# A change to a kernel

A Trainium2 kernel in raw Bass. Each change is traced through the code before it is run; then its result is given, and at the end why.

## The inputs

From the reference program:

~~~python
D_MODEL = 1024
BATCH = 1
SEQ = 256
DEPTH = 2
GRID_W = 64
CTX_LEN = 256
NORM_EPS = 1e-6
ROPE_BASE = 10000.0
DEEPNORM_ALPHA = (2.0 * DEPTH) ** 0.25
DEEPNORM_BETA = (8.0 * DEPTH) ** -0.25
MLA_HEADS = 8
MLA_Q_LORA = 256
MLA_KV_LORA = 128
MLA_NOPE = 64
MLA_ROPE = 32
MLA_V = 64
MLA_SCALE = (MLA_NOPE + MLA_ROPE) ** -0.5
DN_HEADS = 8
DN_HEAD_DIM = 64
DN_WIDTH = DN_HEADS * DN_HEAD_DIM
DN_CONV = 5
DN_CHUNK = 64
GQA_HEADS = 8
GQA_KV_HEADS = 2
GQA_GROUP = GQA_HEADS // GQA_KV_HEADS
GQA_HEAD_DIM = 64
GQA_SCALE = GQA_HEAD_DIM ** -0.5
WINDOW = 128
Q_BLOCK = 128
N_EXPERTS = 64
TOP_K = 8
N_GROUPS = 8
TOPK_GROUPS = 4
EXPERT_DIM = 256
SHARED_DIM = 256
ROUTED_SCALE = 2.5
EXPERT_BLOCK = 128
IN_SIZES = (MLA_Q_LORA, MLA_KV_LORA, MLA_ROPE,
            3 * DN_WIDTH, 2 * DN_HEADS, 2 * DN_HEADS, DN_WIDTH,
            GQA_HEADS * GQA_HEAD_DIM, GQA_KV_HEADS * GQA_HEAD_DIM, GQA_KV_HEADS * GQA_HEAD_DIM,
            3 * D_MODEL)
D_IN = sum(IN_SIZES)
~~~

The reference program's inputs, by name, type and shape:

~~~text
x: float32 [1, 256, 1024]
c: float32 [1, 1024]
ctx: float32 [1, 256, 1024]
c_ctx: float32 [1024]
w_ada: float32 [2, 1024, 6144]
b_ada: float32 [2, 6144]
w_in: float32 [2, 1024, 6336]
mla_q_norm: float32 [2, 256]
mla_kv_norm: float32 [2, 128]
w_uq: float32 [2, 256, 768]
w_ukv: float32 [2, 128, 1024]
dn_conv: float32 [2, 5, 1536]
dn_a_log: float32 [2, 2, 8]
dn_dt_bias: float32 [2, 2, 8]
dn_norm: float32 [2, 64]
gqa_sink: float32 [2, 8]
w_o_mla: float32 [2, 512, 1024]
w_o_dn: float32 [2, 512, 1024]
w_o_gqa: float32 [2, 512, 1024]
w_out: float32 [2, 1024, 1024]
ln1_g: float32 [2, 1024]
ln1_b: float32 [2, 1024]
w_router: float32 [2, 1024, 64]
router_bias: float32 [2, 64]
w_exp_gate: float32 [2, 64, 1024, 256]
w_exp_up: float32 [2, 64, 1024, 256]
w_exp_down: float32 [2, 64, 256, 1024]
w_sh_gate: float32 [2, 1024, 256]
w_sh_up: float32 [2, 1024, 256]
w_sh_down: float32 [2, 256, 1024]
ln2_g: float32 [2, 1024]
ln2_b: float32 [2, 1024]
~~~

## The kernel

This version passes the check below. Parts that the changes do not touch are left out, as marked.

~~~python
from contextlib import ExitStack
import numpy as np
import concourse.bass as bass
from concourse import mybir
F32 = mybir.dt.float32
I32 = mybir.dt.int32
ALU = mybir.AluOpType
ACT = mybir.ActivationFunctionType
AX = mybir.AxisListType
P = 128
D = 1024
KT = D // P
# ... lines 13 to 15 left out
NT = T // P
# ... lines 17 to 20 left out
H = 8
# ... lines 22 to 30 left out
NE, TOPK, NG, TOPG = 64, 8, 8, 4
# ... lines 32 to 54 left out
def constants():
# ... lines 56 to 82 left out
        for f, nm in ((np.cos, "cos"), (np.sin, "sin")):
# ... lines 84 to 106 left out
    parts["rowsfix"] = np.tile(rows[None, :] - 1, (P, 1))
# ... lines 108 to 117 left out
        self.eng, self.sem, self.n = eng, sem, 0
# ... lines 119 to 123 left out
    def run(self, ins):
        self.add(ins)
        self.sync()
def trunk(nc, a, out, depth=DEPTH):
    with ExitStack() as ctx:
# ... lines 129 to 132 left out
        def sem(name):
            if name not in taken:
                taken[name] = shared[len(taken)]
            return taken[name]
# ... lines 137 to 152 left out
        PS = ctx.enter_context(nc.psum_tensor("PS", [P, 8, 512], F32))
# ... lines 154 to 157 left out
        def cst(name):
            o, n = CAT[name]
            return CB[:, o:o + n]
# ... lines 161 to 177 left out
        s_dve = own_sem("s_dve_chain")
# ... lines 179 to 231 left out
        SHARED_DOWN = CB[:, P:P + 2 * D].rearrange("p (k n) -> p k n", k=2)
# ... lines 233 to 243 left out
        later = {}
# ... lines 245 to 301 left out
        def stage_start():
            s_c, s_ct, s_cs, s_b, s_ps, s_ev, s_rt, s_mt, s_tp, s_te, s_ted = (
# ... lines 304 to 377 left out
        O_MLA, O_GQA, _ = OT
# ... lines 379 to 383 left out
        def stage_z(l, t0):
            s_ps, s_ea, s_ed = (sem(f"s_z_{x}") for x in ("ps", "ea", "ed"))
            s_g, s_ms, s_rt, s_cn, s_tp, s_te, s_pj, s_pe_, s_rq, s_hp, s_he = (
# ... lines 387 to 390 left out
            ss, rt = sm(384, 8), sm(392, 8)
# ... lines 392 to 503 left out
            def pe(e):
# ... lines 505 to 564 left out
                e.wait_ge(s_hp, 2 * len(jobs))
# ... lines 566 to 581 left out
        def stage_gqa(l, t0):
            s_sk, s_tp, s_te = (sem(f"s_gq_{x}") for x in ("sk", "tp", "te"))
            groups = [("k", t) for t in range(NT)] + [("q", t) for t in range(t0, NT)]
            def act(e, ch):
                e.dma_start(sm(0, H), a["gqa_sink"][l:l + 1, :].broadcast_to([P, H])).then_inc(s_sk, 16)
                for i, (kind, t) in enumerate(groups):
                    e.wait_ge(s_tp, i + 1)
                    if kind == "k":
                        e.activation(kT2[:, :, t * P:(t + 1) * P], PS[:, i % 4, 0:256].rearrange("p (g q) -> p g q", g=2), ACT.Copy).then_inc(s_te, 1)
                    else:
                        e.activation(qT[:, 0:4, t * P:(t + 1) * P], PS[:, i % 4, :].rearrange("p (g q) -> p g q", g=4), ACT.Copy, scale=GQA_SCALE).then_inc(s_te, 1)
# ... lines 593 to 602 left out
        def stage_attend(l, gqa, t0):
            nm = f"s_at{int(gqa)}_"
            s_sc, s_mx, s_ex, s_es, s_p, s_t, s_pt, s_pv, s_o = (sem(nm + x) for x in ("sc", "mx", "ex", "es", "p", "t", "pt", "pv", "o"))
# ... lines 606 to 614 left out
            s_ab, s_ap, s_ae, s_at, s_am = (sem(f"s_ada_{x}") for x in ("b", "p", "e", "t", "m"))
# ... lines 616 to 624 left out
            def pe(e):
                def scores(s):
                    t, hp = steps[s]
# ... lines 628 to 631 left out
                    if not gqa:
                        for j in range(2):
                            h = 2 * hp + j
                            e.matmul(PS[:, (2 * s + j) % 4, 0:nk], qT[0:QK, h, tile], kTm[0:QK, h, 0:nk], start=True, stop=True).then_inc(s_sc, 1)
                        return
                    for c in range(0, nk, 256):
                        for j in range(2):
                            r = slice(64 * j, 64 * j + 64)
                            m = e.matmul(PS[:, (2 * s + j) % 4, c:c + 256], qT[r, hp, tile], kT2[r, hp // 2, c:c + 256], start=True, stop=True)
                            if t < 2:
                                m.then_inc(s_sc, 1)
                    if t >= 2:
                        far = slice((5 - t) * P, (6 - t) * P)
                        for j in range(2):
                            e.matmul(PS[:, (2 * s + j) % 4, far], ident, cst(f"win{t - 2}")[:, far], start=False, stop=True, skip_group_check=True).then_inc(s_sc, 1)
# ... lines 647 to 655 left out
                def values(s):
                    t, hp = steps[s]
# ... lines 658 to 689 left out
            def act(e, ch):
                for s in range(n + late + 1):
# ... lines 692 to 703 left out
                    if 0 <= p < n:
                        nk = keys(p) // P
                        for j in range(2):
# ... lines 707 to 710 left out
                            e.activation(PT[:, i % 4, 0:nk, :], PS[:, 4 + j, 0:nk * P].rearrange("p (k q) -> p k q", k=nk), ACT.Copy).then_inc(s_pt, 1)
                    p = s - late - 1
                    if p >= 0:
                        t, hp = steps[p]
                        e.wait_ge(s_pv, 2 * p + 2)
                        e.activation(dst[:, hp, t * P:(t + 1) * P], PS[:, 6, 0:P], ACT.Copy).then_inc(s_o, 1)
# ... lines 717 to 726 left out
            def dve(e, ch):
# ... lines 728 to 730 left out
                for s in range(n + lag):
                    if s < n:
                        t, hp = steps[s]
                        nk = keys(s)
                        for j in range(2):
                            i = 2 * s + j
                            e.wait_ge(s_sc, i + 1)
# ... lines 738 to 742 left out
                        if gqa:
                            ch.sync()
                            ch.run(e.tensor_tensor(pair(nmx, s), pair(nmx, s), nsink[:, 2 * hp:2 * hp + 2], ALU.min))
                            e.tensor_tensor(pair(ds, s), pair(nmx, s), sink[:, 2 * hp:2 * hp + 2], ALU.add).then_inc(s_mx, 1)
# ... lines 747 to 793 left out
        def stage_dn_prep(l, t0):
            nm = f"s_dp_"
            s_w, s_zp, s_xc, s_cv, s_sl, s_tp, s_te, s_cw, s_ab, s_sq, s_ss, s_rt, s_sc, s_nrm, s_nrp, s_qp, s_qe, s_g, s_gp, s_ga, s_gb, s_gz, s_rv, s_bg, s_dz, s_m, s_cd, s_df, s_e = (
                sem(nm + x) for x in ("w", "zp", "xc", "cv", "sl", "tp", "te", "cw", "ab", "sq", "ss", "rt", "sc", "nrm", "nrp", "qp", "qe", "g", "gp", "ga", "gb", "gz", "rv", "bg", "dz", "m", "cd", "df", "e"))
# ... lines 798 to 804 left out
            rt, ss = sm(640, NT, 16), sm(912, NT, 16)
# ... lines 806 to 816 left out
            def act(e, ch):
# ... lines 818 to 830 left out
                def scalars():
                    e.wait_ge(s_gp, 1)
# ... lines 833 to 857 left out
                for m in range(12 + 2):
                    if m >= 2:
                        i = m - 2
                        e.wait_ge(s_tp, i + 1)
                        e.activation(DT[:, tiles_of(i), i * P:(i + 1) * P], PS[:, 2 + i % 2, :].rearrange("p (t c) -> p t c", t=NT)[:, tiles_of(i)], ACT.Copy).then_inc(s_te, 1)
# ... lines 863 to 873 left out
                    if m == 11:
                        e.wait_ge(s_ss, NT + 1)
                        e.activation(rt, ss, ACT.Sqrt).then_inc(s_rt, 1)
                    if m == 12:
                        for i, (t, which) in enumerate(turns):
                            e.wait_ge(s_qp, i + 1)
                            dst = (qTd, kTd)[which]
                            e.activation(dst[:, :, t * P:(t + 1) * P], PS[:, 4 + i % 2, :].rearrange("p (j q) -> p j q", j=4), ACT.Copy).then_inc(s_qe, 1)
# ... lines 882 to 885 left out
                    if m < 12:
# ... lines 887 to 891 left out
                        e.activation(XC[:, m % 2, segs(m), 2:2 + SEG], PS[:, m % 2, :].rearrange("p (s n) -> p s n", s=2)[:, segs(m)], ACT.Copy).then_inc(s_xc, 1)
            def dve(e, ch):
# ... lines 894 to 921 left out
                def differences():
                    e.wait_ge(s_cd, 1)
                    for u in range(2):
                        e.tensor_tensor(DD[:, :, u], PS[:, 4 + u, :].rearrange("p (q j n) -> p q j n", q=2, j=4), per_parity(gc[:, u, 0]), ALU.subtract).then_inc(s_df, 1)
# ... lines 926 to 928 left out
                def norms():
# ... lines 930 to 932 left out
                    e.sem_inc(s_sc, 1)
# ... lines 934 to 967 left out
            def pe(e):
# ... lines 969 to 974 left out
                def scalars():
# ... lines 976 to 982 left out
                    x.then_inc(s_gp, 1)
                def decays():
                    e.wait_ge(s_m, 1)
# ... lines 986 to 1028 left out
            def pool(e, ch):
# ... lines 1030 to 1034 left out
                m.then_inc(s_m, 1)
# ... lines 1036 to 1049 left out
                e.wait_ge(s_sc, 1)
# ... lines 1051 to 1058 left out
        def stage_dn_scan(l, t0):
            nm = f"s_ds_"
            (s_m, s_gc, s_df, s_e, s_fa, s_fm, s_dt, s_kk, s_kq, s_qk, s_a, s_n, s_n0, s_jm, s_vk, s_vb, s_kg, s_tk, s_tq,
             s_ws, s_t, s_wt, s_vn, s_kv, s_o1, s_o2, s_S, s_od, s_S2) = (sem(nm + x) for x in (
                 "m", "gc", "df", "e", "fa", "fm", "dt", "kk", "kq", "qk", "a", "n", "n0", "jm", "vk", "vb", "kg", "tk", "tq",
                 "ws", "t", "wt", "vn", "kv", "o1", "o2", "S", "od", "S2"))
            s_r, s_tr, s_tc, s_x, s_xm, s_y = ([sem(f"{nm}{x}{g}") for g in range(2)] for x in ("r", "tr", "tc", "x", "xm", "y"))
# ... lines 1066 to 1129 left out
            def pe(e):
                rev, blk = cst("rev"), cst("blk")
                quads = [(u, c, c if u == 0 else 1 - c) for u in range(2) for c in range(2)]
                def decays(s):
                    e.wait_ge(s_m, s + 1)
# ... lines 1135 to 1290 left out
            def act(e, ch):
# ... lines 1292 to 1320 left out
                def v_new(s, k):
                    e.wait_ge(s_wt, 2 * s + k + 1)
                    e.activation(VN, steps(0), ACT.Copy).then_inc(s_vn, 1)
                e.sem_inc(s_e, 2)
                turned_keys(0)
                for s in range(n):
# ... lines 1327 to 1338 left out
                    e.activation(VK.rearrange("p t h n -> p t (h n)"), PS[:, RT:RT + 2, :], ACT.Copy).then_inc(s_vk, 1)
# ... lines 1340 to 1351 left out
            def dve(e, ch):
                def differences(s):
                    e.wait_ge(s_gc, s + 1)
                    for u in range(2):
                        e.tensor_tensor(DD[:, :, u], PS[:, RT + u, :].rearrange("p (q j n) -> p q j n", q=2, j=4), per_parity(gc[:, u, s]), ALU.subtract).then_inc(s_df, 1)
# ... lines 1357 to 1377 left out
                def level_r(s, v, g):
                    e.wait_ge(s_y[g], 5 * s + v)
                    r = seconds(flat(R[s % 2][:, g]), v)
                    e.tensor_tensor(r, r, all_cols(of_set(XY[g], 32), v), ALU.subtract).then_inc(s_r[g], 1)
# ... lines 1382 to 1384 left out
                def values_left(s, k):
# ... lines 1386 to 1393 left out
                    e.tensor_tensor(v, v, VN.rearrange("p q j n -> p (q j n)"), ALU.subtract).then_inc(s_t, 1)
# ... lines 1395 to 1453 left out
            def pool(e, ch):
                def decay_columns(s):
                    for u in range(2):
                        m = e.tensor_tensor(DD[:, :, u], per_parity(g2[:, u, s]), cst("tri").rearrange("p (a b n) -> p a b n", a=1, b=1).broadcast_to([P, 2, 4, CH]), ALU.mult)
                    m.then_inc(s_m, 1)
# ... lines 1459 to 1490 left out
                e.sem_inc(s_m, 1)
# ... lines 1492 to 1531 left out
        def stage_merge(l, t0):
            nm = f"s_mg_"
            s_gp, s_sg, s_op, s_tm, s_mt, s_ld, s_yp, s_ye, s_var, s_std, s_nx, s_next, s_t1, s_u, s_tp, s_te, s_up = (
                sem(nm + x) for x in ("gp", "sg", "op", "tm", "mt", "ld", "yp", "ye", "var", "std", "nx", "next", "t1", "u", "tp", "te", "up"))
            s_ud = [sem(f"{nm}ud{i}") for i in range(2)]
            s_ln = sem(nm + "ln")
            s_nw, s_sum, s_sq, s_ss, s_rt, s_z, s_o, s_turned, s_dn, s_zn = (sem(f"s_do_{x}") for x in ("nw", "sum", "sq", "ss", "rt", "z", "o", "turned", "dn", "zn"))
            nw = sm(576, HD)
            ss, rt = sm(640, NT, H), sm(672, NT, H)
# ... lines 1541 to 1556 left out
            s_xl = sem(nm + "xl")
# ... lines 1558 to 1562 left out
            def pe(e):
# ... lines 1564 to 1569 left out
                for b in range(3):
                    for mt in range(0 if b else made, KT):
# ... lines 1572 to 1576 left out
                        if i >= KT:
                            e.wait_ge(s_sg, i - 1)
                        elif i >= 4:
                            e.wait_ge(s_sg, i - 3)
                        for k in range(KT):
                            m = e.matmul(PS[:, gate_bank(i), n1:T], w[:, k, (mt % 4) * P:(mt % 4 + 1) * P], UT[:, k, n1:T], start=k == 0, stop=k == KT - 1)
                        m.then_inc(s_gp, 1)
                        if mt % 4 == 3:
                            e.wait_ge(s_gp, i + 1 - made)
# ... lines 1586 to 1597 left out
                    for mt in range(KT):
# ... lines 1599 to 1601 left out
                        else:
                            e.wait_ge(s_sg, KT - 1 + i)
# ... lines 1604 to 1611 left out
                for ti in range(nt + 1):
                    if ti < nt:
                        t = tiles[ti]
                        for c in range(2):
# ... lines 1616 to 1618 left out
                            if i >= 4:
                                e.wait_ge(s_ye, i - 3)
                            for k in range(KT):
                                m = e.matmul(PS[:, 4 + i % 4, :], MT[:, k, t * P:(t + 1) * P], w[c][:, k, :], start=k == 0, stop=k == KT - 1)
                            m.then_inc(s_yp, 1)
                    if ti == nt:
                        e.wait_ge(s_yp, 2 * nt)
                        e.sem_inc(s_wfree, 1)
                        e.sem_inc(s_wfree, 1)
                        e.wait_ge(s_ye, 2 * nt - 2)
# ... lines 1629 to 1640 left out
            def act(e, ch):
# ... lines 1642 to 1651 left out
                for i in range(0, nt, 2):
                    e.wait_ge(s_ss, i // 2 + 1)
                    e.activation(rt[:, t0 + i:t0 + i + 2], ss[:, t0 + i:t0 + i + 2], ACT.Sqrt).then_inc(s_rt, 1)
                for i in range(made):
                    e.activation(gate_of(i), gate_of(i), ACT.Sigmoid).then_inc(s_sg, 1)
                for i in range(made, 3 * KT):
                    e.wait_ge(s_gp, i + 1 - made)
                    if i >= KT:
                        e.wait_ge(s_tm, i - KT + 1)
                    if i == made and more:
                        e.activation(gate_of(i)[:, 0:2 * P], gate_of(i)[:, 0:2 * P], ACT.Sigmoid)
                        e.activation(gate_of(i)[:, 2 * P:], PS[:, gate_bank(i), 2 * P:T], ACT.Sigmoid).then_inc(s_sg, 1)
                    else:
                        e.activation(gate_of(i), PS[:, gate_bank(i), n0:T], ACT.Sigmoid).then_inc(s_sg, 1)
# ... lines 1666 to 1670 left out
                    if i == KT - 1:
                        for j, t in enumerate(tiles):
                            e.wait_ge(s_turned, j + 1)
                            e.activation(O_DN[:, :, t * P:(t + 1) * P], PS[:, 4 + t, :].rearrange("p (j q) -> p j q", j=4), ACT.Copy).then_inc(s_dn, 1)
# ... lines 1675 to 1678 left out
                for i, t in enumerate(tiles):
                    root(e, i, s_var, s_std)
                    for g in range(2):
                        e.wait_ge(s_tp, 2 * i + g + 1)
                        e.activation(UT[:, 4 * g:4 * g + 4, t * P:(t + 1) * P],
                                     PS[:, (2 * i + g) % 4, :].rearrange("p (k q) -> p k q", k=4), ACT.Copy).then_inc(s_te, 1)
                    e.wait_ge(s_up, i + 1)
                    e.dma_start(u_d[t * P:(t + 1) * P, :], up[:, i % 2, :]).then_inc(s_ud[i % 2], 16)
            later["turned", l] = lambda e: e.wait_ge(s_te, 2 * nt)
# ... lines 1688 to 1699 left out
            def dve(e, ch):
# ... lines 1701 to 1726 left out
                for i in range(3 * KT):
                    mt = i % KT
                    e.wait_ge(s_op, i + 1)
                    e.wait_ge(s_sg, i + 1)
# ... lines 1731 to 1745 left out
                for ti, t in enumerate(tiles):
                    st, mv, rs = sm(0, 2, 6), sm(16 + 4 * ti, 2), sm(48 + ti, 1)
                    for c in range(2):
                        i = 2 * ti + c
                        e.wait_ge(s_yp, i + 1)
                        o = slice(c * 512, (c + 1) * 512)
                        e.tensor_tensor(ty[:, i % 2, :], PS[:, 4 + i % 4, :], GM[:, t // 2, 0, o], ALU.mult).then_inc(s_ye, 1)
                        e.wait_ge(s_ye, i + 1)
# ... lines 1754 to 1770 left out
                    ch.run(e.scalar_tensor_tensor(out=X[:, t, :], in0=X[:, t, :], scalar=mv[:, 0:1], in1=LNB[:, 0], op0=ALU.subtract, op1=ALU.mult))
# ... lines 1772 to 1785 left out
        FS = ar(0, NT, D)
        R0 = 4096
        DEST = ar(R0, NT, NE)
        RV = ar(R0 + 256, NT, NE)
        WK = sm(1000, TOPK, NT)
        M0 = R0 + 512
        XG = ar(M0, 2, 512)
        BASE = ar(M0 + 7300, NBASE * 3)
        def stage_route(l, t0):
            nm = f"s_ro_"
            s_b, s_lg, s_lc, s_lt, s_sc, s_m, s_ct, s_bi, s_be, s_gp, s_sg, s_h, s_hp, s_he, s_yp, s_ye, s_wk = (
                sem(nm + x) for x in ("b", "lg", "lc", "lt", "sc", "m", "ct", "bi", "be", "gp", "sg", "h", "hp", "he", "yp", "ye", "wk"))
            tiles = range(t0, NT)
            nt = len(tiles)
            Q0 = M0 + 2048
            SC, SEL, MK, EQ, CUM, TMP = (ar(Q0 + 256 * i, NT, NE) for i in (0, 1, 2, 4, 5, 7))
            W, RM, TW = (ar(M0 + 7500 + 256 * i, NT, NE) for i in range(3))
            PR = ar(Q0 + 2048, NT, NG, NG)
            PE_ = ar(Q0 + 2304, NT, NG, NG)
# ... lines 1805 to 1808 left out
            CNT, NBK, CB_, T64 = (ar(Q0 + 2880 + 64 * i, NE) for i in range(4))
# ... lines 1810 to 1816 left out
            HTs = ar(Q0 + 4224, 2, 2, P)
# ... lines 1818 to 1821 left out
            be, over, v1, v2, CATOT = (sm(268 + i, 1) for i in range(5))
# ... lines 1823 to 1826 left out
            later["bias", l] = lambda e: e.dma_start(BIAS, a["router_bias"][l:l + 1, :].broadcast_to([P, NE])).then_inc(s_b, 16)
            def act(e, ch):
                e.wait_ge(s_lt, 1)
                e.activation(SC[:, t0:NT].rearrange("p (h c) n -> p h c n", h=2), PS[:, 0, 256:256 + nh].rearrange("p (c h n) -> p h c n", h=2, n=NE), ACT.Sigmoid).then_inc(s_sc, 1)
                def gated(i):
                    e.wait_ge(s_gp, i + 1)
                    if i >= 2:
                        e.wait_ge(s_h, i - 1)
                    e.activation(SGs[:, i % 2], PS[:, 4 + i % 2, 0:FE], ACT.Silu)
                    e.activation(UPs[:, i % 2], PS[:, 4 + i % 2, FE:2 * FE], ACT.Copy).then_inc(s_sg, 1)
                gated(0)
                for i in range(nt):
                    if i + 1 < nt:
                        gated(i + 1)
                    e.wait_ge(s_hp, i + 1)
                    e.activation(HTs[:, i % 2], PS[:, 2, 0:256].rearrange("p (k q) -> p k q", k=2), ACT.Copy).then_inc(s_he, 1)
                    for c in range(2):
                        e.wait_ge(s_yp, 2 * i + c + 1)
                        e.activation(FS[:, t0 + i, c * 512:(c + 1) * 512], PS[:, 6 - 3 * c, :], ACT.Copy).then_inc(s_ye, 1)
                    if t0 and i == nt - 1:
                        e.wait_ge(s_bi, 1)
                        e.dma_start(blk_d.rearrange("(p c) o -> p (c o)", c=2), BEI[:, :]).then_inc(s_be, 16)
                        e.wait_ge(s_be, 16)
                        e.dma_start(EXPERT[:, :], blk_d.rearrange("p o -> o p")).then_inc(s_be, 16)
            def sp_after(e):
                if t0 == 0:
                    e.wait_ge(s_bi, 1)
                    e.dma_start(blk_d.rearrange("(p c) o -> p (c o)", c=2), BEI[:, :]).then_inc(s_be, 16)
                    e.wait_ge(s_be, 16)
                    e.dma_start(EXPERT[:, :], blk_d.rearrange("p o -> o p")).then_inc(s_be, 16)
                    e.wait_ge(s_be, 32)
            later["list_there", l] = lambda e: e.wait_ge(s_be, 32)
            def pool(e, ch):
                for i in range(nt):
                    e.wait_ge(s_sg, i + 1)
                    if i >= 2:
                        e.wait_ge(s_hp, i - 1)
                    e.tensor_tensor(HS[:, i % 2], SGs[:, i % 2], UPs[:, i % 2], ALU.mult).then_inc(s_h, 1)
# ... lines 1865 to 1867 left out
            def gate_up(e, i, halves):
                t = t0 + i
                if i >= 2:
                    e.wait_ge(s_sg, i - 1)
# ... lines 1872 to 1874 left out
                if halves[-1]:
                    m.then_inc(s_gp, 1)
# ... lines 1877 to 1882 left out
                gate_up(e, 0, range(2))
            later["first_gate_up", l] = first_gate_up
            def pe(e):
                def counts():
                    e.wait_ge(s_m, 1)
                    for t in tiles:
                        for t2 in range(t0, t + 1):
                            m = e.matmul(PS[:, 1, t * NE:(t + 1) * NE], cst("ones" if t2 < t else "before"), MK[:, t2, :], start=t2 == t0, stop=t2 == t)
                    for t in tiles:
                        m = e.matmul(PS[:, 1, 256:256 + NE], cst("ones"), MK[:, t, :], start=t == t0, stop=t == NT - 1)
                    m.then_inc(s_ct, 1)
                def turned_inputs(i):
                    e.wait_ge(s_h, i + 1)
                    if i >= 1:
                        e.wait_ge(s_he, i)
                    for k in range(2):
                        m = e.transpose(PS[:, 2, k * P:(k + 1) * P], HS[:, i % 2, k * P:(k + 1) * P], ident)
                    m.then_inc(s_hp, 1)
                def out(i, c):
                    e.wait_ge(s_he, i + 1)
                    if i >= 1:
                        e.wait_ge(s_ye, 2 * i + c - 1)
                    for k in range(2):
                        m = e.matmul(PS[:, 6 - 3 * c, :], HTs[:, i % 2, k, :], wd[:, k, c * 512:(c + 1) * 512], start=k == 0, stop=k == 1)
                    m.then_inc(s_yp, 1)
                first_rows = moe[l]["first_rows"]
                later["turned", l](e)
                router = ROUTER if last else slot(("rsd", l), 2 * D, KT, NE)
                wd = SHARED_DOWN if last else slot(("rsd", l), 0, 2, D)
                if last:
# ... lines 1913 to 1919 left out
                m.then_inc(s_lg, 1)
                e.wait_ge(s_lc, 1)
                for c in range(nh // P):
                    m = e.transpose(PS[:, 0, 256 + c * P:256 + (c + 1) * P], LOGITS[:, c * P:(c + 1) * P], ident)
                m.then_inc(s_lt, 1)
# ... lines 1925 to 1954 left out
                    first_rows(e, 1)
                    out(3, 1)
                    first_rows(e, 2)
                e.wait_ge(s_yp, 2 * nt)
                if not last:
                    e.sem_inc(s_wfree, 2)
            def dve(e, ch):
                R = slice(t0, NT)
                def row_values():
                    for t in tiles:
                        ch.add(e.tensor_tensor_scan(RM[:, t, :], ones, MK[:, t, :], 0.0, ALU.mult, ALU.add))
                    ch.sync()
                    ch.run(e.tensor_tensor(RM[:, R], RM[:, R], MK[:, R], ALU.mult))
                    ch.run(e.tensor_scalar(RV[:, R], RM[:, R], 2.0 * T, -2.0 * (T + FAR), ALU.mult, ALU.add))
                    ch.run(e.tensor_tensor(RV[:, R], RV[:, R], cst("tokid")[:, R].rearrange("p (t o) -> p t o", o=1).broadcast_to([P, nt, NE]), ALU.add))
                def sorted_entries():
                    turns, nb = TURNS[l], len(blocks_of_turn(l))
                    pos = PS[:, 1, t0 * NE:NT * NE].rearrange("p (t n) -> p t n", t=nt)
                    ch.run(e.tensor_tensor(DU[:, R], pos[:, :, 0:FIXED], tb(cst("placefix"), FIXED), ALU.add))
                    ch.run(e.tensor_tensor(DF[:, R], DU[:, R], MK[:, R, 0:FIXED], ALU.mult))
                    ch.run(e.tensor_scalar(DF[:, R], DF[:, R], 1.0, None, ALU.subtract))
                    moe[l]["first_one_hot"](e, 0, DF)
                    moe[l]["first_one_hot"](e, 1, DF)
                    moe[l]["first_index"](e, 0)
                    kind = lambda j: GRP[:, j * NE:(j + 1) * NE]
                    before = lambda j: EXC[:, j * NE:(j + 1) * NE]
                    upto = lambda j: CUMG[:, (j + 1) * NE - 1:(j + 1) * NE]
                    ch.run(e.scalar_tensor_tensor(out=CNT, in0=PS[:, 1, 256:256 + NE], scalar=1.0, in1=cst("rowsfix"), op0=ALU.subtract, op1=ALU.subtract))
                    ch.run(e.tensor_scalar(kind(0), CNT, float(2 * UNIT), None, ALU.is_gt))
                    for m in range(1, nt * P // ENTRY):
                        ch.run(e.scalar_tensor_tensor(out=kind(0), in0=CNT, scalar=float(2 * UNIT + m * ENTRY), in1=kind(0), op0=ALU.is_gt, op1=ALU.add))
                    ch.run(e.scalar_tensor_tensor(out=LEFT, in0=kind(0), scalar=-float(ENTRY), in1=CNT, op0=ALU.mult, op1=ALU.add))
                    ch.run(e.tensor_scalar(kind(1), LEFT, float(UNIT), None, ALU.is_gt))
                    ch.run(e.scalar_tensor_tensor(out=kind(2), in0=LEFT, scalar=0.0, in1=kind(1), op0=ALU.is_gt, op1=ALU.subtract))
                    ch.run(e.tensor_tensor_scan(CUMG, cst("ones")[:, 0:1].broadcast_to([P, 3 * NE]), GRP, 0.0, ALU.mult, ALU.add))
# ... lines 1990 to 1992 left out
                    ch.run(e.tensor_scalar(T64[:, 0:turns], cst("iota")[:, 0:turns], 0.5, v1, ALU.subtract, ALU.is_lt))
# ... lines 1994 to 2002 left out
                    e.sem_inc(s_bi, 1)
                    moe[l]["first_one_hot"](e, 2, DF)
                    ch.run(e.tensor_tensor(EXC, CUMG, GRP, ALU.subtract))
                    ch.add(e.tensor_tensor(NA, kind(1), before(1), ALU.mult))
                    ch.run(e.tensor_tensor(CA, kind(2), before(2), ALU.mult))
                    ch.add(e.tensor_tensor(NA, NA, CA, ALU.add))
                    ch.run(e.tensor_tensor(T64, kind(0), before(0), ALU.add))
                    ch.run(e.tensor_tensor(T64, NA, T64, ALU.subtract))
                    moe[l]["first_index"](e, 1)
                    ch.add(e.tensor_scalar(T64, T64, float(ENTRY), None, ALU.mult))
                    ch.add(e.scalar_tensor_tensor(out=NA, in0=kind(0), scalar=float(ENTRY), in1=cst("rowsfix"), op0=ALU.mult, op1=ALU.add))
                    ch.run(e.scalar_tensor_tensor(out=CA, in0=before(0), scalar=float(ENTRY), in1=cst("rowsfix"), op0=ALU.mult, op1=ALU.subtract))
# ... lines 2015 to 2020 left out
                    ch.run(e.tensor_tensor(DF[:, R], pos[:, :, 0:FIXED], tb(cst("rowsfix")[:, 0:FIXED], FIXED), ALU.is_le))
# ... lines 2022 to 2029 left out
                e.wait_ge(s_lg, 1)
                e.tensor_copy(LOGITS, PS[:, 0, 0:nh]).then_inc(s_lc, 1)
                later["tail_over", l](e)
                ch.run(e.memset(XG, 0.0))
                e.wait_ge(s_b, 16)
                e.wait_ge(s_sc, 1)
# ... lines 2036 to 2060 left out
                ch.add(e.tensor_tensor(MK[:, R], SEL[:, R], thr, ALU.is_gt))
                ch.run(e.tensor_tensor(EQ[:, R], SEL[:, R], thr, ALU.is_equal))
                ch.run(e.tensor_reduce(NGT[:, R], MK[:, R], AX.X, ALU.add))
                ch.run(e.tensor_scalar(NGT[:, R], NGT[:, R], -1.0, float(TOPK), ALU.mult, ALU.add))
                ones = cst("ones")[:, 0:NE]
                for t in tiles:
                    ch.add(e.tensor_tensor_scan(CUM[:, t, :], ones, EQ[:, t, :], 0.0, ALU.mult, ALU.add))
# ... lines 2068 to 2070 left out
                ch.run(e.tensor_tensor(MK[:, R], MK[:, R], EQ[:, R], ALU.add))
                e.sem_inc(s_m, 1)
                row_values()
                ch.run(e.tensor_tensor(W[:, R], SC[:, R], MK[:, R], ALU.mult))
                later["rows_stored", l](e)
                if t0:
                    moe[l]["first_cleared"](e)
                e.wait_ge(s_ct, 1)
                if t0:
                    sorted_entries()
                else:
                    ch.run(e.tensor_copy(CNT, PS[:, 1, 256:256 + NE]))
                    ch.run(e.tensor_scalar(NBK, CNT, 0.0, None, ALU.is_gt))
                    for b in range(1, nt * P // CAP):
                        ch.run(e.scalar_tensor_tensor(out=NBK, in0=CNT, scalar=float(b * CAP), in1=NBK, op0=ALU.is_gt, op1=ALU.add))
                    pos = PS[:, 1, t0 * NE:NT * NE].rearrange("p (t n) -> p t n", t=nt)
                    ch.run(e.tensor_scalar(NA, CNT, float(CAP), None, ALU.is_gt))
                    for m in range(2, T // (2 * CAP) + 1):
                        ch.run(e.scalar_tensor_tensor(out=NA, in0=CNT, scalar=float((2 * m - 1) * CAP), in1=NA, op0=ALU.is_gt, op1=ALU.add))
                    ch.run(e.scalar_tensor_tensor(out=NBK, in0=NA, scalar=-2.0, in1=NBK, op0=ALU.mult, op1=ALU.add))
                    ch.add(e.tensor_tensor_scan(CA, ones, NA, 0.0, ALU.mult, ALU.add))
                    ch.run(e.tensor_tensor_scan(CB_, ones, NBK, 0.0, ALU.mult, ALU.add))
                    ch.run(e.tensor_copy(CATOT, CA[:, NE - 1:NE]))
                    ch.run(e.tensor_tensor(be, CA[:, NE - 1:NE], CB_[:, NE - 1:NE], ALU.add))
                    ch.run(e.tensor_scalar(be, be, 0.5, CA[:, NE - 1:NE], ALU.mult, ALU.max))
                    ch.run(e.tensor_scalar(be, be, 0.5, None, ALU.mult))
                    ch.run(e.tensor_scalar(T64[:, 0:TURNS[t0 > 0]], cst("iota")[:, 0:TURNS[t0 > 0]], be, None, ALU.is_lt))
                    ch.run(e.tensor_reduce(n64, T64[:, 0:TURNS[t0 > 0]], AX.X, ALU.add))
                    ch.run(e.scalar_tensor_tensor(out=over, in0=n64, scalar=2.0, in1=CA[:, NE - 1:NE], op0=ALU.mult, op1=ALU.subtract))
                    ch.run(e.tensor_scalar(T64, CB_, cst("rowid"), None, ALU.is_le))
                    ch.run(e.tensor_reduce(be, T64, AX.X, ALU.add))
                    ch.add(e.tensor_scalar(BEI[:, 1:2], be, float(NE - 1), None, ALU.min))
# ... lines 2103 to 2107 left out
                    ch.run(e.tensor_tensor(v2, v2, v1, ALU.subtract))
                    ch.run(e.tensor_scalar(be, CA[:, NE - 1:NE], cst("rowid"), None, ALU.is_le))
                    ch.run(e.scalar_tensor_tensor(out=v1, in0=v2, scalar=be, in1=v1, op0=ALU.mult, op1=ALU.add))
                    ch.run(e.tensor_scalar(BEI[:, 0:1], v1, float(NE - 1), None, ALU.min))
                    e.sem_inc(s_bi, 1)
                    ch.run(e.tensor_tensor(T64, CB_, NBK, ALU.subtract))
                    ch.run(e.tensor_scalar(T64, T64, float(CAP), float(AFTER_A), ALU.mult, ALU.add))
                    ch.run(e.scalar_tensor_tensor(out=T64, in0=CA, scalar=-2.0 * CAP, in1=T64, op0=ALU.mult, op1=ALU.add))
                    ch.add(e.tensor_tensor(CA, CA, NA, ALU.subtract))
                    ch.run(e.tensor_scalar(NA, NA, 2.0 * CAP, None, ALU.mult))
                    ch.run(e.tensor_scalar(CA, CA, 2.0 * CAP, 1.0, ALU.mult, ALU.add))
                    ch.add(e.tensor_tensor(DEST[:, R], pos, tb(CA, NE), ALU.add))
                    ch.run(e.tensor_tensor(TMP[:, R], pos, tb(NA, NE), ALU.is_ge))
# ... lines 2121 to 2124 left out
                    ch.run(e.tensor_scalar(be, over, float(CAP), float(AFTER_A), ALU.mult, ALU.add))
                    ch.add(e.tensor_scalar(places[:, :, 2], tb_, float(CAP), float(AFTER_A), ALU.mult, ALU.add))
                    ch.add(e.tensor_scalar(places[:, :, 0], tb_, 2.0 * CAP, None, ALU.mult))
                    ch.add(e.tensor_scalar(places[:, :, 1], tb_, 2.0 * CAP, float(CAP), ALU.mult, ALU.add))
                    ch.add(e.tensor_scalar(PLB, tb_, -float(CAP), be, ALU.mult, ALU.add))
                    ch.run(e.tensor_scalar(PLA, tb_, CATOT, None, ALU.is_ge))
                    ch.run(e.tensor_tensor(PLB, PLB, PLA, ALU.mult))
                    ch.run(e.tensor_tensor(places[:, :, 0], places[:, :, 0], PLB, ALU.add))
                    ch.run(e.scalar_tensor_tensor(out=places[:, :, 1], in0=PLA, scalar=-float(8 * AFTER_A), in1=places[:, :, 1], op0=ALU.mult, op1=ALU.add))
                ch.run(e.tensor_tensor(DEST[:, R], DEST[:, R], MK[:, R], ALU.mult))
                ch.run(e.tensor_scalar(DEST[:, R], DEST[:, R], 1.0, None, ALU.subtract))
                if t0 == 0:
                    ch.run(e.tensor_copy(NPAIR[:, :], n64[0:1]))
                if t0 == 0:
                    moe[l]["first_cleared"](e)
                    e.wait_ge(s_be, 32)
                    moe[l]["first_blocks"](e)
                else:
                    moe[l]["first_index"](e, 2)
            def weights_of_sum(e, ch):
# ... lines 2145 to 2148 left out
                ch.run(e.tensor_scalar(W[:, R], W[:, R], ROUTED_SCALE, None, ALU.mult))
                for k in range(TOPK):
                    ch.run(e.scalar_tensor_tensor(out=TW[:, R], in0=RM[:, R], scalar=float(k + 1), in1=W[:, R], op0=ALU.is_equal, op1=ALU.mult))
                    ch.run(e.tensor_reduce(WK[:, k, R], TW[:, R], AX.X, ALU.add))
                e.sem_inc(s_wk, 1)
            later["weights_of_sum", l] = weights_of_sum
            later["weights_there", l] = lambda e: e.wait_ge(s_wk, 1)
            return dict(act=act, pe=pe, dve=dve, pool=pool, sp_after=sp_after)
        def expert_slots():
            return BIG[:, 27904 - 2 * 6144:27904 + 2 * 6144].rearrange("p (s n) -> p s n", s=SLOTS)
        def stage_experts(l, t0):
            m_ = moe[l] = {k: [sem(f"s_moe_{k}{q}") for q in range(2)] for k in MOE} | moe_dma[l]
            s_own = sem("s_moe_own")
            s_tick = sem("s_moe_tick")
            m_["wl"] = [sem(f"s_moe_wl{i}") for i in range(SLOTS)]
# ... lines 2164 to 2198 left out
            def scatter(e, b):
                q, h = b % 2, parts_of(b)
                e.indirect_dma_start(out=y_d.rearrange("t (h n) -> (t h) n", h=h), out_offset=bass.IndirectOffsetOnAxis(ap=IXS[:, q:q + 1], axis=0),
                                     in_=YB[:, q, 0:width_of(b)], in_offset=None,
                                     bounds_check=h * TOPK * T - 1, oob_is_err=False).then_inc(s("sc", q), 16)
# ... lines 2204 to 2217 left out
            def pool(e, ch):
# ... lines 2219 to 2221 left out
                with e.Fori(0, pairs(e)) as i:
                    for b in range(nb + 1):
# ... lines 2224 to 2227 left out
                        if b:
                            e.wait_ge(s("ye", 1 - b % 2), upto(i, b - 1, 2))
# ... lines 2230 to 2250 left out
            def down(e, i, b):
                q, sl, n, cols = b % 2, slot_of[b], slots_of(b), width_of(b)
                e.wait_ge(s("hte", q), upto(i, b))
                e.wait_ge(s("ye", q), upto(i, b))
# ... lines 2255 to 2287 left out
            def act(e, ch):
                def turned_rows(b):
                    q, per = b % 2, width_of(b) // P
                    e.activation(XT[:, q, 0:per], PS[:, q, 0:width_of(b)].rearrange("p (k n) -> p k n", k=per), ACT.Copy).then_inc(s("xt", q), 1)
                e.wait_ge(s("tr", 0), 1)
                turned_rows(0)
                with e.Fori(0, pairs(e)) as i:
                    for b in range(nb):
                        q = b % 2
                        e.wait_ge(s("gu", q), upto(i, b, nb // 2 + 2))
                        e.wait_ge(s("h", q), upto(i, b))
                        hid = 2 * FE // parts_of(b)
                        e.activation(SGL[:, q, 0:hid], PS[half(0), 2 + q, 0:hid], ACT.Silu).then_inc(s("sg", q), 1)
# ... lines 2301 to 2305 left out
                        e.activation(HT[:, q, 0:2 * slots_of(b)], PS[:, 4, 0:2 * slots_of(b)], ACT.Copy).then_inc(s("hte", q), 1)
                m_["ahead"](e)
                n = pairs(e)
                for q in range(2):
                    e.wait_ge(s("xg", q), upto(n, 2 - q) * 16)
                    ch.run(e.activation(LAST, ident[:, 0:1], ACT.Copy))
                    e.wait_ge(s("sc", q), upto(n, 0) * 16)
                    ch.run(e.activation(LAST, ident[:, 0:1], ACT.Copy))
            def one_hot(e, b, dest, base, x, own):
                q, n = b % 2, slots_of(b)
                e.tensor_tensor(DC[:, t0:NT].rearrange("p (t o) -> p t o", o=1), dest[:, t0:NT, x],
                                base.rearrange("p (t o) -> p t o", o=1).broadcast_to([P, len(tiles), 1]), ALU.subtract).then_inc(s_own, 1)
# ... lines 2318 to 2360 left out
            def dve(e, ch):
                def results(i, b, own):
                    q = b % 2
                    e.wait_ge(s("y", q), upto(i, b, nb // 2 + 1))
                    e.wait_ge(s("sc", q), upto(i, b) * 16)
                    e.tensor_copy(IXS[:, q:q + 1], IXV[:, b:b + 1]).then_inc(s_own, 1)
                    e.wait_ge(s_own, own + 1)
                    e.tensor_copy(YB[:, q, 0:width_of(b)], PS[:, 5 + q, 0:width_of(b)]).then_inc(s("ye", q), 1)
                later["list_there", l](e)
                with e.Fori(0, pairs(e)) as i:
                    for b in range(nb):
# ... lines 2372 to 2374 left out
                        e.wait_ge(s("sg", q), upto(i, b))
# ... lines 2376 to 2431 left out
        def stage_combine(l, t0):
            more = l < depth - 1
            nm = f"s_cb_"
            s_ld, s_dg, s_sm, s_dn, s_ad, s_var, s_std, s_x, s_tp, s_te, s_ted, s_out = (
                sem(nm + x) for x in ("ld", "dg", "sm", "dn", "ad", "var", "std", "x", "tp", "te", "ted", "out"))
            NB, KB = 8, 2
            per = TOPK // KB
            s_yr = [sem(f"{nm}yr{i}") for i in range(NB)]
# ... lines 2440 to 2517 left out
            def dve(e, ch):
                def first(i):
                    t = tiles[i]
                    for k in range(KV):
# ... lines 2522 to 2525 left out
                        e.scalar_tensor_tensor(out=FS[:, t, :], in0=YR[(i * per + k // KB) % NB][:, k % KB, :], scalar=WK[:, k, t:t + 1], in1=FS[:, t, :], op0=ALU.mult, op1=ALU.add).then_inc(s_dn, 1)
# ... lines 2527 to 2558 left out
        for l in range(depth):
            t0 = 0 if l < DEPTH - 1 else 2
            phase(*([("u0", stage_start)] if l == 0 else []), (f"z{l}", stage_z, l, t0), (f"matt{l}", stage_attend, l, False, t0),
                  (f"gqa{l}", stage_gqa, l, t0), (f"gatt{l}", stage_attend, l, True, t0))
            phase((f"dnp{l}", stage_dn_prep, l, t0), (f"dns{l}", stage_dn_scan, l, t0))
            phase((f"mrg{l}", stage_merge, l, t0), (f"rt{l}", stage_route, l, t0), (f"ex{l}", stage_experts, l, t0), (f"cb{l}", stage_combine, l, t0))
# ... lines 2565 to 2571 stand in the diff
            met[who] = met.get(who, 0) + 1
            e.drain().then_inc(s_bar, 1)
            e.wait_ge(s_bar, 5 * met[who])
        def send(sp, upto):
# ... lines 2576 to 2584 left out
        def run_phase(e, which, n):
            for name, st in phases[n]:
                if which in st:
                    st[which](e, chains[which]) if which in chains else st[which](e)
                if name[:-1] not in JOINED:
# ... lines 2590 to 2653 left out
~~~

## The check

Each version is built for the chip and then run in the instruction-level simulator with its race detector on. The run must end, and the outputs must be finite and agree with the reference within bounds. A version can fail by a data race, a semaphore race, a deadlock, NaN or inf, wrong values, a read of memory that it has not written, or a refusal by the build. The simulator fills memory that was never written with NaN and refuses most reads of bytes that still belong to an earlier tile. The race detector takes semaphore waits and drains, with what follows from them, as order. Queue order serves between TensorE's matmuls and transposes, except in the row-tile case below; on another engine it does not order a compute instruction's write after an earlier compute instruction's read, whatever the distance. It also counts as data races, when nothing orders them, two engines on one PSUM bank and 32-partition quadrant, reads included; two matmuls from different row tiles of one tiling mode into one bank and quadrant; and two Pool instructions in which different Q7 cores both read or both write the same 16 partitions, the cores being counted from each operand's start partition. A wait on an engine's compute instruction covers its earlier compute instructions. Most reads of SBUF or PSUM bytes last written under another tensor's name are refused, padding included.

## Change 1, to the kernel above

~~~diff
--- before.py
+++ after.py
@@ -2565,7 +2565,7 @@
         stage_of_experts = {f"ex{l}": l for l in range(depth)}
         last_of = {l: n for n, l in moe_after.items()}
         uses = {"u0": 4, "matt0": 10, "gatt0": 10, "z": len(ZCH) + 1, "dnp": 3, "dns": 1, "mrg": 11, "rt0": 2}
-        JOINED = ('u', 'mrg')
+        JOINED = ('u', 'mrg', 'rt')
         sent = ended = 0
         met = {}
         def barrier(e, who):
~~~

### Trace

1. The diff has one hunk. `JOINED = ('u', 'mrg')` gains `'rt'`. `name[:-1]` turns "rt0" and "rt1" into "rt", so `if name[:-1] not in JOINED:` is now false after both route stages. No buffer, bank, shape or semaphore name changes.

2. What goes away: the body under that `if` is left out. The fragment beside it, `e.drain().then_inc(s_bar, 1)` and `e.wait_ge(s_bar, 5 * met[who])`, is evidently the barrier it reaches. Five engines drain and meet there, so between "rt" and "ex" every engine's compute work was ordered before the others' next stage. Now each engine walks from its route list straight into its expert list. `met[who]` counts meetings per engine, so skipping on all five keeps `5 * met` consistent. SP's own list is not printed.

3. Question: do the two stages share semaphores? Route names start with `s_ro_` and experts' with `s_moe_`. `sem(name)` gives `shared[len(taken)]` per new name, and both stages stand in the same `phase(...)` call. Their semaphores are distinct, so no count is mixed.

4. PSUM against ACT. Route's ACT reads bank 2 into `HTs`, banks 6 and 3 (`6 - 3 * c`) into `FS`, and banks 4 and 5 in `gated`. Route's PE ends on `e.wait_ge(s_yp, 2 * nt)`, which covers its own matmuls and not ACT's last reads (`s_ye`). In the printed lines experts use banks 0 and 1 for rows, `2 + q` for gate/up, 4 for turned hidden values and `5 + q` for results. Block 0's gate/up needs `XT`, which ACT writes in `turned_rows(0)` and signals by `s("xt", q)`. That instruction follows every route ACT instruction, and a wait on it covers the earlier ones. If PE waits for `xt` as its operand requires, banks 2 to 6 are closed; PE's line is left out.

5. PSUM against DVE. Route's DVE reads bank 1 through `pos` as late as `DEST`/`TMP` for l=0 and the `is_le` line for l=1. For l=0, `first_blocks` comes after all of these on DVE, and gathered rows depend on its indices, so row transposes come later. For l=1, `first_index(e, 2)` follows the last `pos` read, but blocks 0 and 1 get indices earlier; PE's `first_rows` hooks already ran inside route in the passing code. This closes for l=0 and leaves l=1 resting on unseen lines.

6. NPAIR. The loop count is written by `ch.run(e.tensor_copy(NPAIR[:, :], n64[0:1]))` on DVE when `t0 == 0`. It is read through `pairs(e)`, in `with e.Fori(0, pairs(e)) as i:` on pool, act and dve, and presumably by PE and SP for weights. `ch.run` advances DVE's own chain; no printed semaphore tells another engine that NPAIR is there.
- DVE: its own chain orders it.
- ACT: `e.wait_ge(s("tr", 0), 1)` comes before `pairs(e)`. The transpose needs rows from `first_blocks`, after NPAIR, so this is ordered.
- Pool: route's pool list ends soon after `s_sg`/`s_hp` multiplies, which never wait for DVE. Lines 2219-2221 before its loop are left out.

7. SP for l=0: `sp_after` waits `s_bi` 1, then `s_be` 16, then 32. DVE raises `s_bi` by `e.sem_inc(s_bi, 1)` and only then runs `T64`, `CA`, `DEST`, `places` and others, about twenty instructions, before NPAIR. DVE's own `e.wait_ge(s_be, 32)` is after the write but orders nothing for SP. So SP can have `s_be` at 32 while NPAIR is still to be written. The removed barrier was the visible order between that copy and SP's read in the expert loop.

8. Weight slots. `expert_slots()` covers BIG columns 15616 to 40192. Route's PE frees its slots for l=0 by `e.sem_inc(s_wfree, 2)` after `s_yp`, and `wd` is read until then. After `sp_after`, SP may start expert weights without the barrier; whether it waits on `s_wfree` there is left out. A second possible race of the same kind.

9. EXPERT for l=1: ACT issues the list DMA without waiting for 32, but `later["list_there", l]` waits `s_be` 32 on DVE. ACT's drain does not stand for its list DMA's landing, so the old barrier was not its cover. This closes for DVE.

10. Weighing: the ACT banks close by `xt`. The NPAIR write against Pool's or SP's read has no printed order after the barrier goes, and the expert slots are a second doubt. An unseen wait inside `pairs` or the left-out lines could close both. The forecast is a data race on NPAIR, or else on the slots, in layer 0.

Verdict before the run: it fails with a data race (chance of passing: 36 in 100).

### Result

The version failed with a data race.

~~~text
PsumBankConflict: PSUM bank conflict (core 0): PE WRITE(PS) and the earlier DVE READ(PS) both use PSUM bank 1, partitions 0-31, and nothing orders them: the earlier instruction is DVE instruction #2766 and engine PE is only synchronized with DVE instructions through #2757.
Prior Instruction I-17610 : DVE TensorTensor out=[dt.float32@SM_set+312:[[1040, 128], [1, 8]]] in=[dt.float32@PS_set+640:[[4096, 128], [64, 2], [1, 4]], dt.float32@CB_set+2857:[[2925, 128], [0, 2], [1, 4]]] op=AluOpType.is_le  update:S[s_dve_chain]++1
Current Instruction I-16781 :  PE Matmult wait:S[s_moe1_xg1]>=R[PE_tmp_16778] out=[dt.float32@PS_set+512:[[4096, 128], [1, 128]]] in=[dt.float32@CB_set:[[2925, 128], [1, 128]], dt.float32@BIG_set+5120:[[40192, 128], [1, 128]]] start_tensor_calc=True stop_tensor_calc=True is_transpose=True tile_size=(128, 128) tile_position=(0, 0) 
~~~

## Trying a fix

Step 5 left layer 1 open, and there it fails. PE's transpose writes bank 1 (PS+512), waiting on `s_moe1_xg1`, the arrival of block 1's rows. DVE #2766 is the `is_le` on `pos`, reading bank 1 at PS+640, where 512 + `t0 * NE` = 640. `sorted_entries` calls `first_index(e, 1)` before that line, so the rows likely reach PE through an index already finished: PE knows DVE only through #2757. `'rt'` in `JOINED` removed the meeting that ordered the rest. A repair can make PE wait until DVE has ended its route list. A drain there also covers left-out reads of `pos`, the third index's PSUM read and the NPAIR copy for PE. Reusing `s_m` needs no further semaphore: its first count is consumed before DVE passes `s_ct`.

~~~diff
--- before.py
+++ after.py
@@ -1959,4 +1959,5 @@
                 if not last:
                     e.sem_inc(s_wfree, 2)
+                e.wait_ge(s_m, 2)
             def dve(e, ch):
                 R = slice(t0, NT)
@@ -2142,4 +2143,5 @@
                 else:
                     moe[l]["first_index"](e, 2)
+                e.drain().then_inc(s_m, 1)
             def weights_of_sum(e, ch):
                 R = slice(t0, NT)
~~~

PE enters the expert list only after DVE's drain, so no bank 1 write can meet `is_le`. The removed meeting already required both route lists to end, so the wait adds no cycle. The second count of `s_m` follows PE's wait for one through `s_ct`. ACT, Pool and SP still run freely past the route stage; a later SBUF race among them in layer 1 is the main risk. Chance of passing: 68 in 100.

The patched version passed the check.

The run confirms that ordering PE after DVE's route list is enough for the check; nothing was run on a chip. The patch cures the race but over-orders: PE also waits for DVE's work after the last `pos` read, which the reported pair does not need. That the transpose stands after the new wait is not printed; the pass bears it out. The layer 0 wait is not proven necessary. That the drain covers a third PSUM read guesses at left-out lines. "ACT, Pool and SP still run freely" is wrong for ACT: `e.wait_ge(s("tr", 0), 1)` holds its expert list, evidently for PE's row transposes. Whether Pool and SP run freely rests on left-out lines.

## Why change 1 failed

The deciding rule is the check's: two engines on one PSUM bank and 32-partition quadrant need an order, even at disjoint columns, as these are. Before the change, the drains and the meeting of the five engines after the route stage gave it. The Trainium skill's PSUM page says the chip does not arbitrate: overlapping accesses collide, with an error and wrong reads. A run on a chip could so end in that error, with wrong values in DVE's read (not run).

The trace in hindsight. The forecast of a data race was right, but by a wrong cause: step 10 put it "on NPAIR, or else on the slots, in layer 0", and the true pair lies on bank 1 in layer 1. Step 5 had the right read and reason, that "blocks 0 and 1 get indices earlier", but left it open and did not follow block 1's transpose into bank 1.

Step 7's "The removed barrier was the visible order" rested on left-out lines. The patched version gives SP and Pool no printed wait for the NPAIR copy and passes, so left-out code likely orders those reads. Step 8's slots rested on left-out lines too, and SP gains no printed wait there. The pass settles both for the simulator only.

Step 6's claim that Pool's multiplies "never wait for DVE" is false: `s_sg` follows ACT's `e.wait_ge(s_lt, 1)`, and PE raises `s_lt` only after `s_lc` from DVE. That comes long before the NPAIR copy and does not order it.

Two smaller points leave the conclusions as they were. Step 3 gives the experts' names the prefix `s_moe_`, but the report names `s_moe1_xg1`. Step 4's list of ACT's reads omits bank 0, which the sigmoid into `SC` reads; PE's later wait on `s_h`, through Pool and `s_sg`, covers that read.

To carry over. When a barrier between two stages is removed, list for each PSUM bank and 32-partition quadrant each engine's last access before it and every other engine's first access after it, reads included. Check that the waits before the later access cover the earlier one, not merely an earlier instruction that made the later one's input.
